# A change to a kernel

A Trainium2 kernel in Tile. Each change is traced through the code before it is run; then its result is given, and at the end why.

## The inputs

From the reference program:

~~~python
D_MODEL = 1024
BATCH = 1
SEQ = 256
DEPTH = 1
N_HEADS_ATTN = 8
HEAD_DIM = 64
ATTN_WIDTH = N_HEADS_ATTN * HEAD_DIM
MOBA_BLOCK = 256
MOBA_TOPK = 3
Q_CHUNK = 32
ROPE_THETA = 500000.0
ROT_DIM = HEAD_DIM // 4
CONV_WIDTH = 512
CONV_K = 3
N_BRANCH = 2
IN_COLS = 3 * ATTN_WIDTH + 3 * CONV_WIDTH + N_BRANCH * D_MODEL
N_GROUPS = 4
EXPERTS_PER_GROUP = 8
N_EXPERTS = N_GROUPS * EXPERTS_PER_GROUP
TOPK_IN_GROUP = 2
D_EXPERT = 512
MOE_BLOCK = 128
N_MOD = 6
EPS = 1e-6
PLE_DIM = 256
HG_HEADS = 4
HG_DK = 128
HG_DV = 128
HG_KW = HG_HEADS * HG_DK
HG_VW = HG_HEADS * HG_DV
HG_CHUNK = 64
FOX_HEADS = 8
FOX_DH = 64
FOX_W = FOX_HEADS * FOX_DH
FOX_BLOCK = 128
D_FF = ((-(-8 * D_MODEL // 3) + 255) // 256) * 256
OFF_HG_Q = 0
OFF_HG_F = OFF_HG_Q + HG_KW
OFF_HG_I = OFF_HG_F + HG_KW
OFF_HG_G = OFF_HG_I + HG_VW
OFF_FOX_Q = OFF_HG_G + HG_VW
OFF_FOX_K = OFF_FOX_Q + FOX_W
OFF_FOX_V = OFF_FOX_K + FOX_W
OFF_FOX_F = OFF_FOX_V + FOX_W
OFF_GATE = OFF_FOX_F + FOX_HEADS
def setup_inputs(seed=0):
    out = dict(first_inputs(seed))
    for name, value in second_inputs(seed + 1).items():
        if name != "x":
            out[name + "_2"] = value
    return out
def setup_inputs(seed=0):
    import zlib
    import numpy as np
    out = dict(_drawn_inputs(seed))
    spreads = {}
    factors = {'g_norm1': 4.88,
     'g_norm2': 12.185,
     'g_q': 38.724,
     'g_k': 33.949,
     'conv_b': 37.905,
     'b_rg': 200.0,
     'b_re': 64.0,
     'norm_mix_g_2': 5.412,
     'hg_lb_logits_2': 8.0,
     'hg_onorm_g_2': 31.927,
     'fox_q_norm_g_2': 168.137,
     'fox_k_norm_g_2': 184.277,
     'norm_ffn_g_2': 23.02,
     'norm_ple_g_2': 200.0,
     'p_2': 10.075,
     'w_ple_gate_2': 21.269,
     'w_ple_proj_2': 10.056,
     'fox_f_bias_2': 7.11}
    for name, (base, spread) in spreads.items():
        noise = np.random.default_rng([zlib.crc32(name.encode()), seed]).standard_normal(out[name].shape)
        drawn = base * np.exp(spread * noise) if base else spread * noise
        out[name] = __import__('jax').numpy.asarray(drawn.astype(out[name].dtype))
    for name, factor in factors.items():
        out[name] = (out[name] * factor).astype(out[name].dtype)
    return out
~~~

## The kernel

This version passes the check below. Parts that the changes do not touch are left out, as marked.

~~~python
from contextlib import ExitStack
import numpy as np
import concourse.bass as bass
import concourse.tile as tile
from concourse import mybir
F32 = mybir.dt.float32
F32R = mybir.dt.float32r
BF16 = mybir.dt.bfloat16
I32 = mybir.dt.int32
AF = mybir.ActivationFunctionType
OP = mybir.AluOpType
AX = mybir.AxisListType
PSUM = bass.MemoryType.PSUM
P = 128
T = 256
D = 1024
NE = 32
CAP = 64
EPS = 1e-6
NEG = -1.0e30
D_FF = 2816
RAW, SPL = 7, 4
RING_KINDS = ["w"] * 4 + ["r"] * RAW + ["s"] * SPL + ["w"] * 2
PLE_AT = 1, 1
RING = len(RING_KINDS)
LN_EXP = "natural_log_exp_and_others"
TABLES = {AF.Ln: LN_EXP, AF.Exp: LN_EXP, AF.Abs: LN_EXP, AF.Sigmoid: "sigmoid_and_others",
          AF.Silu: "silu_and_others"}
INPUTS = [
    "x", "c", "w_ada", "b_ada", "g_norm1", "g_norm2", "w_in", "g_q", "g_k", "conv_w", "conv_b",
    "w_pa", "w_pb", "w_o", "w_rg", "b_rg", "w_re", "b_re", "w1", "w3", "w2", "p_2",
    "norm_mix_g_2", "w_in_2", "hg_lb_logits_2", "hg_onorm_g_2", "fox_f_bias_2",
    "fox_q_norm_g_2", "fox_k_norm_g_2", "w_branch_a_2", "w_branch_b_2", "w_out_2",
    "norm_ffn_g_2", "w_ffn_gate_2", "w_ffn_up_2", "w_ffn_down_2", "norm_ple_g_2",
    "w_ple_gate_2", "w_ple_proj_2",
]
def shape_constants():
    parts, at = [], {}
    def put(name, a):
        a = np.asarray(a, np.float32).reshape(P, -1)
        at[name] = (sum(q.shape[1] for q in parts), a.shape[1])
        parts.append(a)
    i = np.arange(P)
    put("ident", np.eye(P))
    put("every32", (i % 32 == 0).astype(np.float32))
    put("causal", np.where(i[None, :] <= i[:, None], 0.0, NEG))
    put("before", (i[:, None] < i[None, :]).astype(np.float32))
    pos = np.arange(T, dtype=np.float32)
    inv = (np.float32(500000.0) ** (-np.arange(0, 16, 2, dtype=np.float32) / np.float32(16)))
    ang = (pos[:, None] * inv[None, :].astype(np.float32)).astype(np.float32)
    cos, sin = np.cos(ang).reshape(2, P, 8), np.sin(ang).reshape(2, P, 8)
# ... lines 52 to 62 left out
    put("levels", np.tile(lv, (4, 1, 1)))
# ... lines 64 to 68 left out
CONSTS, CONST_AT = shape_constants()
FIRST = sum(CONST_AT["every32"])
class Kernel:
    def __init__(self, ctx, tc, A, out, dbg=None, stop=None):
        self.tc, self.nc, self.A, self.out = tc, tc.nc, A, out
        self.scratch = tc.nc.dram_tensor("scratch", (NE, P, 4), F32, kind="Internal").ap()
        self.dbg = dbg or {}
        self.stop = stop
        pool = lambda name, bufs, **k: ctx.enter_context(tc.tile_pool(name=name, bufs=bufs, **k))
# ... lines 78 to 89 left out
    def raw(self):
        return self.raw_p.tile([P, 2048], F32, tag="raw", name="raw")
    def work(self, name="w", dt=F32):
        return self.wk.tile([P, 1024], dt, tag="wk", name=name)
    def spare(self, name):
        return self.wk.tile([P, 1024], F32, tag="xs", name=name, bufs=2)
    def half(self, name, dt=F32, n=512):
        return self.hf.tile([P, n], dt, tag="hf", name=name)
    def mm(self, dt=F32):
        return self.ps_mm.tile([P, 512], dt, tag="mm", name="mm")
    def pa(self):
        return self.ps_a.tile([P, 512], F32, tag="pa", name="pa")
    def at(self):
        return self.ps_b.tile([P, 512], F32, tag="pb", name="pb")
    def act(self, out, in_, func, **kw):
        nc, tc = self.nc, self.tc
        kept = mybir.DependencyInfo(mybir.DependencyClass.NoSync, mybir.DependencyReason.DATA)
        if TABLES[func] != self.tables:
            self.tables = TABLES[func]
            load = nc.scalar.preload_act_table_set(self.tables)
            if self.last_act is not None:
                tc.add_manual_dep(load.ins, self.last_act, kept, reason="order of activation tables")
            self.last_act = load.ins.name
        i = nc.scalar.activation(out=out, in_=in_, func=func, **kw)
        if self.last_act is not None:
            tc.add_manual_dep(i.ins, self.last_act, kept, reason="order of activation tables")
        self.last_act = i.ins.name
    def small(self, shape, name, bufs=None, dt=F32):
        return self.sm.tile(shape, dt, tag=name, name=name, **({"bufs": bufs} if bufs else {}))
    def c(self, name):
        o, n = CONST_AT[name]
        return self.cst[:, o:o + n]
    def dump(self, name, ap, dst=None):
        if name in self.dbg:
            self.nc.sync.dma_start(dst(self.dbg[name]) if dst else self.dbg[name], ap)
    def load_cols(self, W, c0, nk, ncol):
        return self.load_rows(W, 0, nk, c0, ncol)
    def load_rows(self, W, k0, nk, c0, ncol, ahead=False):
        key = (W.tensor.name, W.offset, k0, nk, c0, ncol)
        if key in self.loaded:
            return self.loaded.pop(key)
        r = self.raw()
        v = r[:, :nk * ncol].rearrange("p (k c) -> p k c", k=nk)
        self.nc.sync.dma_start(
            v, W[k0 * P:(k0 + nk) * P, c0:c0 + ncol].rearrange("(k p) c -> p k c", p=P))
        if ahead:
            self.loaded[key] = v
        return v
    def split_w(self, v):
        nc = self.nc
        a, b = v.shape[1], v.shape[2]
        hi = self.spl_p.tile([P, a, b], F32R, tag="hi", name="hi")
        lo = self.spl_p.tile([P, a, b], F32R, tag="lo", name="lo")
        nc.scalar.activation(out=hi, in_=v, func=AF.Copy)
        nc.vector.tensor_tensor(out=lo, in0=v, in1=hi.bitcast(F32), op=OP.subtract)
        return hi, lo
    def split_x(self, src, hi, lo):
        nc = self.nc
        nc.scalar.activation(out=hi, in_=src, func=AF.Copy)
        nc.vector.tensor_tensor(out=lo, in0=src, in1=hi.bitcast(F32), op=OP.subtract)
    def mm3(self, out, l, r, first, last, skip=False):
        nc = self.nc
        (lh, ll), (rh, rl) = l, r
        kw = {"skip_group_check": True} if skip else {}
        nc.tensor.matmul(out, lh, rh, start=first, stop=False, **kw)
        nc.tensor.matmul(out, lh, rl, start=False, stop=False, **kw)
        nc.tensor.matmul(out, ll, rh, start=False, stop=last, **kw)
    def stat(self, W, cols, xT, nk, consume):
        wide = 2048 // nk
        for c0 in range(cols[0], cols[1], wide):
            v = self.load_cols(W, c0, nk, min(wide, cols[1] - c0))
            for o in range(0, v.shape[2], 256):
                j = (c0 + o - cols[0]) // 256
                yield from self.stat_unit(v[:, :, o:o + 256], xT, nk, lambda ps: consume(j, ps))
    def stat_unit(self, v, xT, nk, consume):
        sub = 1024 // nk
        ps = self.mm()
        parts = {}
        for h in range(2):
            c = h * 128 // sub
            if c not in parts:
                parts[c] = self.split_w(v[:, :, c * sub:(c + 1) * sub])
            hi, lo = parts[c]
            o = (h * 128) % sub
            for k in range(nk):
                self.mm3(ps[:, h * 256:(h + 1) * 256], (hi[:, k, o:o + 128], lo[:, k, o:o + 128]), xT(k),
                         k == 0, k == nk - 1)
            if h == 1:
                consume(ps)
            yield
    def moving(self, W, c0, xT, nk, consume, split=()):
        split = list(split)
        ps = [self.mm(), self.mm()]
        for k0 in range(0, nk, 4):
            v = None if split else self.load_rows(W, k0, 4, c0, 512)
            last = k0 + 4 == nk
            parts = [self.split_w(v[:, s:s + 2, :]) for s in (0, 2)] if last else None
            order = [(t, s) for t in range(2) for s in (0, 2)] if last else [(t, s) for s in (0, 2) for t in range(2)]
            for i, (t, s) in enumerate(order):
                if not last and t == 0:
                    hi, lo = split.pop(0) if v is None else self.split_w(v[:, s:s + 2, :])
                elif last:
                    hi, lo = parts[s // 2]
# ... lines 193 to 199 left out
                if i % 2:
                    yield
    @staticmethod
    def weave(main, side, pace=1.0):
        due = 0.0
        for _ in main:
            due += pace
            while due >= 1.0:
                next(side, None)
                due -= 1.0
        for _ in side:
            pass
    @staticmethod
    def run_all(*gens):
        for g in gens:
            for _ in g:
                pass
# ... lines 217 to 229 left out
    def square_sum(self, ss, t, h, x=None):
        sq = self.half("sq")
        self.nc.scalar.activation(out=sq, in_=(x or self.xres)[t][:, h * 512:(h + 1) * 512], func=AF.Square,
                                  accum_out=ss[:, t, h:h + 1])
    def row_rstd(self, ss):
        s = self.small([P, 2], "rss2")
        self.nc.vector.tensor_tensor(out=s, in0=ss[:, :, 0], in1=ss[:, :, 1], op=OP.add)
        return self.rstd(s, D, [P, 2])
    def sums(self):
        return self.small([P, 2, 2], "rss")
    def operands(self, name="hT"):
        hi = [self.work(name + "h", F32R) for _ in range(2)]
        lo = [self.work(name + "l", F32R) for _ in range(2)]
        def xT(k):
            s = slice((k % 4) * 256, (k % 4) * 256 + 256)
            return hi[k // 4][:, s], lo[k // 4][:, s]
        return xT
# ... lines 247 to 262 left out
    def rstd_rows(self, r, name):
        nc = self.nc
        ps = self.at()
        for t in range(2):
            nc.tensor.matmul(ps[:, t * P:(t + 1) * P], r[:, t:t + 1].to_broadcast([P, P]), self.c("ident"),
                             start=True, stop=True)
        R = self.half(name)[:, 0:T]
        nc.scalar.activation(out=R, in_=ps[:, 0:T], func=AF.Copy)
        return R.unsqueeze(1).to_broadcast([P, 2, T])
    def first_norm(self):
# ... lines 273 to 284 left out
        for q0 in (0, 2):
            turned = []
            for q in (q0, q0 + 1):
# ... lines 288 to 293 left out
                turned.append(ps.rearrange("p (k t) -> p k t", k=2))
            yield
            for q, p3 in enumerate(turned):
                d = self.xnT[q0 // 2][:, 2 * q:2 * q + 2, :]
                if q == 0:
                    nc.vector.tensor_copy(d, p3)
                else:
                    nc.scalar.activation(out=d, in_=p3, func=AF.Copy)
            yield
    def modulate(self, ks, scale, shift, xT):
        nc = self.nc
        for k in ks:
            hi, lo = xT(k)
            x = self.xnT[k // 4][:, k % 4]
            f = self.half("hTf")[:, 0:T]
            nc.scalar.activation(out=hi, in_=x, func=AF.Identity, scale=scale[:, k:k + 1], bias=shift[:, k:k + 1])
            nc.vector.tensor_scalar(out=f, in0=x, scalar1=scale[:, k:k + 1], scalar2=shift[:, k:k + 1],
                                    op0=OP.mult, op1=OP.add)
            nc.vector.tensor_tensor(out=lo, in0=f, in1=hi.bitcast(F32), op=OP.subtract)
    def rows_of(self, name, groups, queue):
        n = sum(g[2] for g in groups)
        vec = self.const.tile([n, P], F32, name=name)
        o = 0
        for label, a, m in groups:
            a = a[0] if len(a.shape) == 3 else a
            queue.dma_start(vec[o:o + m], a.rearrange("a (k p) -> (a k) p", p=P))
            self.vat[label] = name, o, m
            o += m
        return vec
    def to_cols(self, name, vec):
        n = vec.shape[0]
        ps = self.at()
        self.nc.tensor.transpose(ps[:, :n], vec, self.c("ident")[:n, :n])
        self.cols[name] = self.const.tile([P, n], F32, name=name + "c")
        self.nc.vector.tensor_copy(self.cols[name], ps[:, :n])
    def consts(self):
        nc, A = self.nc, self.A
        self.vat, self.cols = {}, {}
        self.cin = self.const.tile([P, 8], F32, name="cin")
        nc.scalar.dma_start(self.cin, A["c"].rearrange("a (p k) -> (a p) k", k=8))
        self.cst = self.const.tile([P, CONSTS.shape[1]], F32, name="cst")
        nc.scalar.dma_start(self.cst[:, 0:FIRST], A["consts"][:, 0:FIRST])
        self.vec1 = self.rows_of("vec1", [("b1", A["b_ada"][:, 0:2048], 16), ("g_norm1", A["g_norm1"], 8)], nc.scalar)
        self.xres = [self.const.tile([P, D], F32, name=f"xres{t}") for t in range(2)]
# ... lines 338 to 340 left out
        sc = self.const.tile([P, 8], F32, name="silu_c")
        self.act(out=sc, in_=self.cin, func=AF.Silu)
        self.cb = self.const.tile([P, 8, 32], F32, name="cb")
        nc.vector.tensor_copy(self.cb, sc.unsqueeze(2).to_broadcast([P, 8, 32]))
    def consts_next(self):
        nc, A = self.nc, self.A
        self.wrt = self.const.tile([P, 8, 64], F32, name="wrt")
        nc.vector.memset(self.wrt, 0.0)
        nc.sync.dma_start(self.cst[:, FIRST:], A["consts"][:, FIRST:])
        self.gqk = self.const.tile([P, 2, 64], F32, name="gqk")
        self.gfx = self.const.tile([P, 2, 64], F32, name="gfx")
        self.gon = self.const.tile([P, 128], F32, name="gon")
        self.brt = self.const.tile([P, 36], F32, name="brt")
        self.fbias = self.const.tile([8, 1], F32, name="fbias")
        def spread(dst, name, n):
            nc.sync.dma_start(dst, A[name].to_broadcast([P, n]))
# ... lines 357 to 370 left out
    def consts_late(self):
        nc = self.nc
        tile_ = lambda name: self.const.tile([P, P], BF16, name=name)
        self.mask, self.identb, self.bef, self.one = (tile_(n) for n in ("maskb", "identb", "bef", "oneb"))
        self.to_cols("vec2", self.vec2)
        self.gn2c = self.col("g_norm2")
        self.lbs = self.lower_bound()
        nc.vector.tensor_scalar(out=self.gfx[:, 0], in0=self.gfx[:, 0], scalar1=0.125, scalar2=None, op0=OP.mult)
        nc.vector.tensor_copy(self.mask, self.c("causal"))
        nc.vector.tensor_copy(self.identb, self.c("ident"))
        nc.vector.tensor_copy(self.bef, self.c("before"))
        nc.vector.memset(self.one, 1.0)
    def col(self, name):
        tile_, o, n = self.vat[name]
        return self.cols[tile_][:, o:o + n]
    def ada_load(self, j):
        w = self.A["w_ada"][0].rearrange("(p k) c -> p k c", k=8)
        out = []
        for half in range(2):
            v = self.raw().rearrange("p (k c) -> p k c", k=4)
            self.nc.sync.dma_start(v, w[:, 4 * half:4 * half + 4, 512 * j:512 * j + 512])
            out.append(v)
        return out
    def ada_product(self, v):
        nc = self.nc
        ps = self.pa()
        for half in range(2):
            for g in range(4):
                nc.tensor.matmul(ps[32 * g:32 * g + 32], self.cb[:, 4 * half + g, :], v[half][:, g, :],
                                 start=half == 0, stop=half == 1, tile_position=(0, 32 * g))
            yield
        row = self.half("adarow")
        nc.vector.tensor_copy(row, ps)
        self.ada_row = row
    def ada_cols(self, j, row, cols):
        nc = self.nc
        ps = self.at()
        for m in range(4):
            nc.tensor.matmul(ps[:, m:m + 1], row[:, m * P:(m + 1) * P], self.c("every32"), start=True, stop=True)
        o = 4 * (j % 6)
        nc.vector.tensor_tensor(out=cols[:, 4 * (j % 2):4 * (j % 2) + 4], in0=ps[:, 0:4],
                                in1=self.col("b1" if j < 4 else "b2")[:, o:o + 4], op=OP.add)
    def ada(self, j, cols=None, rows=None):
        nc = self.nc
        if rows is not None:
            b = self.half("brow")
            nc.gpsimd.dma_start(b, self.A["b_ada"][:, 512 * j:512 * j + 512].to_broadcast([P, 512]))
        self.run_all(self.ada_product(self.ada_load(j)))
        if cols is not None:
            self.ada_cols(j, self.ada_row, cols)
        else:
            ps = self.at()
            nc.tensor.matmul(ps, self.c("every32").to_broadcast([P, P]), self.ada_row, start=True, stop=True)
            nc.vector.tensor_tensor(out=rows[:, 512 * (j % 2):512 * (j % 2) + 512], in0=ps, in1=b, op=OP.add)
    def head_norm(self, ps, gain, dst, rms=None):
        nc = self.nc
        sq = self.half("hsq")
        nc.scalar.activation(out=sq, in_=ps, func=AF.Square, **({} if rms is None else {"scale": rms}))
        ss = self.small([P, 8], "hss")
        nc.vector.tensor_reduce(out=ss, in_=sq.rearrange("p (h d) -> p h d", h=8), axis=AX.X, op=OP.add)
# ... lines 431 to 450 left out
    def att_prep(self, qk, crow=None):
# ... lines 452 to 457 left out
        if crow is None:
            kT = self.work("kT").rearrange("p (h t) -> p h t", h=4)
            key = lambda h: kT[:, h // 2, :]
        else:
            kz = [self.work("kz").rearrange("p (h t) -> p h t", h=4) for _ in range(2)]
            for i, z in enumerate(kz):
# ... lines 464 to 471 left out
        def put(dst, p4, s, z):
            nc.vector.tensor_copy(dst[0:64, 0:4:2, s], p4[0:64, 2 * z:2 * z + 2])
            nc.scalar.activation(out=dst[64:128, 1:4:2, s], in_=p4[64:128, 2 * z:2 * z + 2], func=AF.Copy)
        for t in range(2):
            s = slice(t * P, (t + 1) * P)
            for half in range(2):
# ... lines 478 to 485 left out
                elif crow is None:
                    nc.vector.tensor_copy(kT[:, :, s], p4)
                else:
                    for z in range(2):
                        put(kz[z], p4, s, z)
                yield
    def attention(self, qk, vt, crow=None, ccol=None):
        nc = self.nc
        ident = self.c("ident")
        yield from self.att_prep(qk, crow)
        qz, key = self.att_q, self.att_key
        mx, nb, sm, rs = (self.small([P, 2, 8], n, 2) for n in ("a_mx", "a_nb", "a_sm", "a_rs"))
        units = [(0, range(0, 4)), (0, range(4, 8))] + [(1, range(2 * i, 2 * i + 2)) for i in range(4)]
        def scores(i):
            t, hs = units[i]
            L = P * (t + 1)
            ps = self.pa()
            pv = ps.rearrange("p (h s) -> p h s", h=len(hs))
            for i, h in enumerate(hs):
                o = pv[:, i, :]
                nc.tensor.matmul(o, qz[h // 4][:, h % 4, t * P:(t + 1) * P], key(h)[:, 0:L], start=True, stop=True)
                nc.tensor.matmul(o[:, L - P:L], self.identb, self.mask, start=False, stop=True,
                                 skip_group_check=True)
            return pv
        def softmax(i, pv):
            t, hs = units[i]
            n = len(hs)
            L = P * (t + 1)
            hsl = slice(hs[0], hs[0] + n)
            nc.vector.tensor_reduce(out=mx[:, t, hsl], in_=pv, axis=AX.X, op=OP.max)
            if ccol is None:
                nc.vector.tensor_scalar(out=nb[:, t, hsl], in0=mx[:, t, hsl], scalar1=-0.125, scalar2=None,
                                        op0=OP.mult)
                scale = 0.125
            else:
                cc = ccol[:, t, hsl]
                nc.vector.tensor_tensor(out=mx[:, t, hsl], in0=mx[:, t, hsl], in1=cc, op=OP.add)
# ... lines 523 to 533 left out
        def turn(pr):
            ps = self.at()
            pt = self.half("a_pt")
            for b in range(4):
                nc.tensor.transpose(ps[:, b * P:(b + 1) * P], pr[:, b * P:(b + 1) * P], ident)
            nc.scalar.activation(out=pt, in_=ps, func=AF.Copy)
            return pt
# ... lines 541 to 543 left out
            ps = self.at()
            o = ps[:, 0:n * 64].rearrange("p (j t) -> p j t", j=n // 2)
            for i, h in enumerate(hs):
                e = 64 * (h % 2)
                for k in range(t + 1):
                    c = i * P * (t + 1) + k * P
                    nc.tensor.matmul(o[e:e + 64, i // 2, :], vt[:, k, 64 * h:64 * h + 64], pt[:, c:c + P],
                                     start=k == 0, stop=k == t)
            s = slice(t * P, (t + 1) * P)
            j = hs[0] // 2
            self.split_x(o, self.att_hi[:, j:j + n // 2, s], self.att_lo[:, j:j + n // 2, s])
        sc = scores(0)
        yield
        for i in range(6):
            nx = scores(i + 1) if i < 5 else None
            pr = softmax(i, sc)
            yield
            pt = turn(pr)
            yield
            values(i, pt)
            yield
            sc = nx
    def att_new(self):
        hi = self.work("ath", F32R).rearrange("p (k t) -> p k t", k=4)
        lo = self.work("atl", F32R).rearrange("p (k t) -> p k t", k=4)
        self.att_hi, self.att_lo = hi, lo
        return lambda k: (hi[:, k, :], lo[:, k, :])
    def merge(self, gate, Wa, ya, Wb, yb):
        nc = self.nc
        mh = [self.work("mh", F32R) for _ in range(2)]
        ml = [self.work("ml", F32R) for _ in range(2)]
        wa = wb = None
        for j in range(4):
            sig = [gate(br, j) for br in range(2)]
            if j % 2 == 0:
                wa = self.load_cols(Wa, j * 256, 4, 512)
                wb = self.load_cols(Wb, j * 256, 4, 512)
            o = (j % 2) * 256
            for w, y, s in ((wb, yb, sig[1]), (wa, ya, sig[0])):
                def cons(ps):
                    nc.vector.tensor_tensor(out=s, in0=ps, in1=s, op=OP.mult)
                self.run_all(self.stat_unit(w[:, :, o:o + 256], y, 4, cons))
            nc.vector.tensor_tensor(out=sig[0], in0=sig[0], in1=sig[1], op=OP.add)
            d = slice((j % 2) * 512, (j % 2) * 512 + 512)
            self.split_x(sig[0], mh[j // 2][:, d], ml[j // 2][:, d])
        def xT(k):
            s = slice((k % 4) * 256, (k % 4) * 256 + 256)
            return mh[k // 4][:, s], ml[k // 4][:, s]
        return xT
    def start(self, w_in, sc1, sh1, hT, proj):
        nc = self.nc
        w = {2: self.ada_load(2), 0: self.ada_load(0)}
        v = [self.load_rows(w_in, 0, 4, 512 * i, 512) for i in range(2)]
        for j in (3, 1):
            w[j] = self.ada_load(j)
        for i in range(2):
            self.load_rows(w_in, 4, 4, 512 * i, 512, ahead=True)
        def scale(h, row):
            k = slice(4 * h, 4 * h + 4)
            self.ada_cols(2 + h, row, sc1)
            nc.vector.scalar_tensor_tensor(out=sc1[:, k], in0=sc1[:, k], scalar=1.0, in1=self.col("g_norm1")[:, k],
                                           op0=OP.add, op1=OP.mult)
        self.to_cols("vec1", self.vec1)
        norm = self.first_norm()
        self.run_all(self.ada_product(w[2]))
        scale(0, self.ada_row)
        a = self.ada_product(w[0])
        next(a)
        next(norm)
        next(norm)
        self.run_all(a)
        q = proj(0, [self.split_w(v[0][:, s:s + 2]) for s in (0, 2)])
        self.ada_cols(0, self.ada_row, sh1)
        next(norm)
        self.modulate((0, 1), sc1, sh1, hT)
        next(q)
        self.modulate((2, 3), sc1, sh1, hT)
        next(q)
        next(norm)
        k = proj(1, [self.split_w(v[1][:, s:s + 2]) for s in (0, 2)])
        a, b = self.ada_product(w[3]), self.ada_product(w[1])
        self.run_all(a)
        row = self.ada_row
        self.run_all(b)
        scale(1, row)
        self.ada_cols(1, self.ada_row, sh1)
        self.modulate((4, 5, 6, 7), sc1, sh1, hT)
        for _ in range(2):
            next(k)
        return q, k
    def block1(self):
        nc, A = self.nc, self.A
        w_in = A["w_in"][0]
        col = lambda n: self.const.tile([P, 8], F32, name=n)
# ... lines 638 to 647 left out
        self.consts_late()
        self.run_all(*proj)
        self.run_all(self.moving(w_in, 1024, hT, 8,
                                 lambda t, ps: nc.scalar.activation(out=vt[:, t], in_=ps, func=AF.Copy)))
        for t in range(2):
            self.rope(t, qk[t])
            self.dump("qk1", qk[t], lambda d: d[t])
        ya = self.att_new()
        ybh = self.work("ybh", F32R)
        ybl = self.work("ybl", F32R)
        cv = {}
        def conv(j, ps):
            i, m = divmod(j, 2)
            if i == 0:
                cv["x", m] = self.half("cx")
                nc.scalar.activation(out=cv["x", m], in_=ps, func=AF.Copy)
            elif i == 1:
                u = self.half("cu", n=516).rearrange("p (j t) -> p j t", j=2)
                nc.vector.memset(u[:, :, 0:2], 0.0)
                nc.vector.tensor_tensor(out=u[:, :, 2:258], in0=ps.rearrange("p (j t) -> p j t", j=2),
                                        in1=cv["x", m].rearrange("p (j t) -> p j t", j=2), op=OP.mult)
                y = self.half("cy")
                for jj in range(2):
                    k = 2 * m + jj
                    s = slice(jj * 256, jj * 256 + 256)
                    w = [self.col("conv_w")[:, 4 * q + k:4 * q + k + 1] for q in range(3)]
                    nc.vector.tensor_scalar(out=y[:, s], in0=u[:, jj, 0:256], scalar1=w[0], scalar2=None, op0=OP.mult)
                    for q in (1, 2):
                        nc.vector.scalar_tensor_tensor(out=y[:, s], in0=u[:, jj, q:q + 256], scalar=w[q],
                                                       in1=y[:, s], op0=OP.mult, op1=OP.add)
                cv["y", m] = y
            else:
                y = cv["y", m]
                for jj in range(2):
                    k = 2 * m + jj
                    s = slice(jj * 256, jj * 256 + 256)
                    nc.vector.scalar_tensor_tensor(out=y[:, s], in0=y[:, s],
                                                   scalar=self.col("conv_b")[:, k:k + 1], in1=ps[:, s],
                                                   op0=OP.add, op1=OP.mult)
                d = slice(m * 512, m * 512 + 512)
                self.split_x(y, ybh[:, d], ybl[:, d])
        yb = lambda k: (ybh[:, k * 256:(k + 1) * 256], ybl[:, k * 256:(k + 1) * 256])
        row = {n: self.work(n) for n in ("ga1", "ga2")}
        self.ga2 = row["ga2"]
        conv_at = [(0, 0), (1, 2), (2, 1)]
        ada = [(4, dict(rows=row["ga1"])), (5, dict(rows=row["ga1"])), (6, dict(cols=self.sh2c)),
               (7, dict(cols=self.sh2c)), (8, dict(cols=self.sc2c)), (9, dict(cols=self.sc2c)),
               (10, dict(rows=row["ga2"])), (11, dict(rows=row["ga2"]))]
        def main():
            n = 0
            for i, b in conv_at:
                for j in range(2):
                    c0 = 1536 + 512 * b + 256 * j
                    yield from self.stat(w_in, (c0, c0 + 256), hT, 8, lambda _, ps: conv(2 * i + j, ps))
                    if (i, j) == PLE_AT:
                        yield from self.ple_proj()
                    for jj, kw in ada[n:n + (2 if n >= 4 else 1)]:
                        self.ada(jj, **kw)
                        n += 1
                        yield
        self.weave(main(), self.attention(qk, vt), 1.2)
        self.router_weights()
        def gate(br, j):
            v = self.load_cols(w_in, 3072 + br * D + j * 256, 8, 256)
            s = self.half("sig")
            self.run_all(self.stat_unit(v, hT, 8, lambda ps: self.act(out=s, in_=ps, func=AF.Sigmoid)))
            return s
        mT = self.merge(gate, A["w_pa"][0], ya, A["w_pb"][0], yb)
        ga1 = row["ga1"]
        ss = self.sums()
        self.x1 = [self.work("x1") for _ in range(2)]
        x1T = [self.spare("x1T") for _ in range(2)]
        for h in range(2):
            for k0 in (0, 4):
                self.load_rows(A["w_o"][0], k0, 4, 512 * h, 512, ahead=True)
        self.fetch_experts(4)
        for h in range(2):
            s = slice(h * 512, h * 512 + 512)
            def fin(t, ps):
                tmp = self.half("res")
                nc.vector.tensor_tensor(out=tmp, in0=ps, in1=ga1[:, s], op=OP.mult)
                x1 = self.x1[t]
                nc.vector.tensor_tensor(out=x1[:, s], in0=self.xres[t][:, s], in1=tmp, op=OP.add)
                ps = self.at()
                for j in range(4):
                    nc.tensor.transpose(ps[:, j * P:(j + 1) * P], x1[:, h * 512 + j * P:h * 512 + (j + 1) * P],
                                        self.c("ident"))
                self.square_sum(ss, t, h, self.x1)
                d = x1T[h].rearrange("p (j t) -> p j t", j=4)[:, :, t * P:(t + 1) * P]
                nc.vector.tensor_copy(d, ps.rearrange("p (j t) -> p j t", j=4))
                nc.gpsimd.tensor_copy(self.xres[t][:, s], x1[:, s])
            self.run_all(self.moving(A["w_o"][0], 512 * h, mT, 8, fin))
        for t in range(2):
            self.dump("x1", self.x1[t], lambda d: d[t])
        self.rstd2 = self.const.tile([P, 2], F32, name="rstd2")
        nc.vector.tensor_copy(self.rstd2, self.row_rstd(ss))
        self.router(x1T, self.rstd2)
    def router_weights(self):
        nc = self.nc
        self.g2c = g = self.const.tile([P, 8], F32, name="g2c")
        nc.vector.scalar_tensor_tensor(out=g, in0=self.sc2c, scalar=1.0, in1=self.gn2c, op0=OP.add,
                                       op1=OP.mult)
        ps = self.at()
        for k in range(8):
            nc.tensor.matmul(ps[:, 0:36], self.sh2c[:, k:k + 1].to_broadcast([P, P]), self.wrt[:, k, 0:36], start=k == 0,
                             stop=k == 7)
        nc.vector.tensor_tensor(out=self.brt, in0=ps[:, 0:36], in1=self.brt, op=OP.add)
        nc.vector.tensor_tensor(out=self.wrt, in0=self.wrt, in1=g.unsqueeze(2).to_broadcast([P, 8, 64]), op=OP.mult)
    def router(self, x1T, r):
# ... lines 757 to 765 left out
        self.lg = self.const.tile([P, 2, 36], F32, name="lg")
# ... lines 767 to 771 left out
    def routing(self):
# ... lines 773 to 775 left out
        t_ = lambda name, shape, dt=F32: self.const.tile(shape, dt, name=name)
        B = lambda a, n: a.unsqueeze(2).to_broadcast([P, 2, n])
        gl = lg[:, :, 0:4]
        def first_max(val, n, tag):
            m = t_("m" + tag, [P, 2])
            v.tensor_reduce(out=m, in_=val, axis=AX.X, op=OP.max)
            oh = t_("oh" + tag, [P, 2, n])
            v.tensor_tensor(out=oh, in0=val, in1=B(m, n), op=OP.is_equal)
            v.tensor_tensor(out=oh, in0=oh, in1=self.c(f"down{n}").unsqueeze(1).to_broadcast([P, 2, n]), op=OP.mult)
            f = t_("f" + tag, [P, 2])
            v.tensor_reduce(out=f, in_=oh, axis=AX.X, op=OP.max)
            v.tensor_tensor(out=oh, in0=oh, in1=B(f, n), op=OP.is_equal)
            return m, oh
# ... lines 789 to 845 left out
    def fetch_experts(self, n):
        while len(self.expert_q) < n and self.expert_next < len(self.expert_order):
# ... lines 848 to 857 left out
            for j, tag in enumerate(("hi", "lo")):
                if kind == "w":
                    v = self.work("ew").rearrange("p (k c) -> p k c", k=2)
                else:
                    v = self.spl_p.tile([P, 2, 512], F32, tag=tag, name=tag)
# ... lines 863 to 865 left out
    def expert_tile(self):
        v = self.expert_q.pop(0)
        self.fetch_experts(RING)
        return v
    def plan_experts(self):
        A = self.A
        self.expert_q, self.expert_order, self.expert_next = [], [], 0
        for e in range(0, NE, 2):
            for W, k0, c0 in ((A["w1"], 0, 0), (A["w1"], 4, 0), (A["w3"], 0, 0), (A["w3"], 4, 0), (A["w2"], 0, 0),
                              (A["w2"], 0, 512)):
                for i in range(2):
                    self.expert_order.append((W[0][e + i, k0 * P:(k0 + 4) * P], c0))
    def gather(self, E, X):
        nc = self.nc
        for k0 in (0, 4):
            ps = self.pa() if k0 else self.at()
            for k in range(k0, k0 + 4):
                o = ps[:, (k - k0) * P:(k - k0 + 1) * P]
                for t in range(2):
                    nc.tensor.matmul(o, self.x1[t][:, k * P:(k + 1) * P], E[:, t], start=t == 0, stop=t == 1)
                if k % 2:
                    nc.scalar.activation(out=X(k), in_=o, func=AF.Identity, scale=self.g2c[:, k:k + 1],
                                         bias=self.sh2c[:, k:k + 1])
                else:
                    nc.vector.tensor_scalar(out=X(k), in0=o, scalar1=self.g2c[:, k:k + 1],
                                            scalar2=self.sh2c[:, k:k + 1], op0=OP.mult, op1=OP.add)
    def moe(self):
# ... lines 893 to 895 left out
        X = self.moe_in(0)
        for e in range(0, NE, 2):
# ... lines 898 to 900 left out
            E = self.half("moeE")[:, 0:T].rearrange("p (t c) -> p t c", t=2)
# ... lines 902 to 907 left out
            if e + 2 < NE:
                X = self.moe_in(e + 2)
            self.moe_down(hid, ET, ws)
    def moe_in(self, e):
        Er = self.half("moeEr")[:, 0:T].rearrange("p (t c) -> p t c", t=2)
        for t in range(2):
            for i in range(2):
                self.nc.vector.tensor_scalar(out=Er[:, t, i * CAP:(i + 1) * CAP], in0=self.c("iota")[:, 0:CAP],
                                             scalar1=self.slot[:, t, e + i:e + i + 1], scalar2=self.rstd2[:, t:t + 1],
                                             op0=OP.is_equal, op1=OP.mult)
        X = self.spare("moeX").rearrange("p (k c) -> p k c", k=8)
        self.gather(Er, lambda k: X[:, k])
        return X
    def moe_back(self, e, E):
# ... lines 922 to 927 left out
        ET = self.half("moeET", F32R)[:, 0:T]
# ... lines 929 to 970 left out
    def scatter(self, ET, yh, yl, sl):
        nc = self.nc
        for t in range(2):
            ps = self.pa()
            nc.tensor.matmul(ps, ET[:, t * P:(t + 1) * P], yh, start=True, stop=False)
            nc.tensor.matmul(ps, ET[:, t * P:(t + 1) * P], yl, start=False, stop=True)
            nc.vector.tensor_tensor(out=self.xres[t][:, sl], in0=self.xres[t][:, sl], in1=ps, op=OP.add)
    def moe_overflow(self):
        nc, tc = self.nc, self.tc
        cnt = nc.values_load(self.maxcnt[0:1, 0:1], min_val=0, max_val=T)
        with tc.If(cnt > CAP):
            sw = self.half("ov_sw")[:, 0:4 * NE].rearrange("p (e j) -> p e j", j=4)
            for t in range(2):
                nc.vector.tensor_copy(sw[:, :, t], self.slot[:, t])
                nc.vector.tensor_copy(sw[:, :, 2 + t], self.We[:, t])
            nc.sync.dma_start(self.scratch.rearrange("e p j -> p e j"), sw)
            with tc.For_i(0, NE, 1) as e:
                self.overflow_expert(e)
    def overflow_expert(self, e):
        nc, A = self.nc, self.A
        col = self.small([P, 4], "ov_col")
        nc.sync.dma_start(col, self.scratch[bass.ds(e, 1)].rearrange("a p j -> p (a j)"))
        def piece(W, k, c0):
            v = self.half("ov_w")
            nc.sync.dma_start(v, W[bass.ds(e, 1), k * P:(k + 1) * P, c0:c0 + 512].rearrange("a p c -> p (a c)"))
            return v
        for off in (CAP, CAP + P):
# ... lines 998 to 1005 left out
            X = [self.half("ov_X").rearrange("p (k j) -> p k j", k=4) for _ in range(2)]
# ... lines 1007 to 1010 left out
            ET = self.half("ov_ET", F32R)
# ... lines 1012 to 1044 left out
    def block2(self):
        nc, A = self.nc, self.A
# ... lines 1047 to 1053 left out
        r = self.const.tile([P, 2], F32, name="rstd3")
        nc.vector.tensor_copy(r, self.row_rstd(ss))
        R = self.rstd_rows(r, "rrow")
# ... lines 1057 to 1059 left out
        def eat_q(j, ps):
            s = slice(j * 512, j * 512 + 512)
            a = self.half("hgq_")
            nc.vector.tensor_tensor(out=three(a), in0=three(ps), in1=R, op=OP.mult)
            self.act(out=qs[:, s], in_=a, func=AF.Sigmoid)
            nc.vector.tensor_tensor(out=qs[:, s], in0=a, in1=qs[:, s], op=OP.mult)
        def eat_f(j, ps):
            s = slice(j * 512, j * 512 + 512)
            nc.vector.tensor_tensor(out=three(fs[:, s]), in0=three(ps), in1=R, op=OP.mult)
            self.act(out=fs[:, s], in_=fs[:, s], func=AF.Sigmoid)
        self.run_all(self.stat(w, (512, 1024), hT, 8, eat_f), self.stat(w, (0, 512), hT, 8, eat_q))
        qk = [self.work("fqk") for _ in range(2)]
        vt = self.work("fvt").rearrange("p (t c) -> p t c", t=2)
        hg = {}
        def fox_in():
            for i in range(2):
                yield from self.moving(w, 2048 + 512 * i, hT, 8, lambda t, ps: self.head_norm(
                    ps, self.gfx[:, i], qk[t][:, 512 * i:512 * i + 512], r[:, t:t + 1]))
            hg["c"] = self.fox_decay(w, hT, R)
            yield from self.moving(w, 3072, hT, 8, lambda t, ps: nc.scalar.activation(
                out=vt[:, t], in_=ps, func=AF.Copy, scale=r[:, t:t + 1]))
        self.weave(fox_in(), self.hgrn_scores(qs, fs, self.lbs, hg), 1.0)
# ... lines 1082 to 1084 left out
        crow, ccol = hg["c"]
        yb = self.att_new()
        ya = {}
        def rest_in():
            for c0, d in ((1024, vi), (1536, sg)):
                yield from self.moving(w, c0, hT, 8, lambda t, ps: nc.scalar.activation(
                    out=d[:, t], in_=ps, func=AF.Copy, scale=r[:, t:t + 1]))
            for br in range(2):
                for j in range(4):
                    g = gates[2 * br + j // 2][:, (j % 2) * 512:(j % 2) * 512 + 512]
                    c0 = 3592 + br * D + j * 256
                    yield from self.stat(w, (c0, c0 + 256), hT, 8,
                                         lambda _, ps: nc.vector.tensor_tensor(out=three(g), in0=three(ps), in1=R,
                                                                               op=OP.mult))
        def chains():
            att = self.attention(qk, vt, crow, ccol)
            for _ in range(12):
                next(att)
                yield
            o = yield from self.hgrn_out(hg, vi, sg)
            yield from att
            yield from self.hgrn_gate(o, sg, ya)
        self.weave(rest_in(), chains(), 1.25)
        for g in gates:
            self.act(out=g, in_=g, func=AF.Sigmoid)
        mT = self.merge(lambda br, j: gates[2 * br + j // 2][:, (j % 2) * 512:(j % 2) * 512 + 512],
                        A["w_branch_a_2"][0], ya["x"], A["w_branch_b_2"][0], yb)
        hT = self.operands("fT")
        ss = self.sums()
        self.residual(A["w_out_2"][0], mT, hT, ss)
        for t in range(2):
            self.dump("x3", self.xres[t], lambda d: d[t])
        hT, r = self.ffn(hT, self.row_rstd(ss))
        for h in range(2):
            s = slice(h * 512, h * 512 + 512)
            def fin(t, ps):
                g = self.half("res")
                self.act(out=g, in_=ps, func=AF.Sigmoid, scale=r[:, t:t + 1])
                nc.vector.tensor_tensor(out=g, in0=g, in1=self.proj[t][:, s], op=OP.mult)
                nc.vector.tensor_tensor(out=g, in0=g, in1=self.xres[t][:, s], op=OP.add)
                nc.sync.dma_start(self.out[0, t * P:(t + 1) * P, s], g)
            self.run_all(self.moving(A["w_ple_gate_2"][0], 512 * h, hT, 8, fin))
    def residual(self, W, xT, hT, ss):
        nc = self.nc
        for h in range(2):
            s = slice(h * 512, h * 512 + 512)
            def fin(t, ps):
                nc.vector.tensor_tensor(out=self.xres[t][:, s], in0=self.xres[t][:, s], in1=ps, op=OP.add)
                if t == 1:
                    self.turned(hT, h, self.col("norm_ffn_g_2"))
                self.square_sum(ss, t, h)
            self.run_all(self.moving(W, 512 * h, xT, 8, fin))
    def lower_bound(self):
        nc = self.nc
        l = self.col("hg_lb_logits_2").rearrange("p (a h) -> p a h", a=2)
        m = self.const.tile([P, 4], F32, name="lbm")
        nc.vector.tensor_tensor(out=m, in0=l[:, 0], in1=l[:, 1], op=OP.max)
        e = self.const.tile([P, 2, 4], F32, name="lbe")
# ... lines 1143 to 1147 left out
        lb = self.const.tile([P, 2, 4], F32, name="lb")
# ... lines 1149 to 1151 left out
    def hgrn_scores(self, qs, fs, lb, out):
# ... lines 1153 to 1167 left out
        self.dump("b", b)
        yield
        qp = [self.work("qp") for i in range(2)]
        kp = [self.work("kp") for i in range(2)]
# ... lines 1172 to 1174 left out
        S = [self.pa() for _ in range(2)]
# ... lines 1176 to 1180 left out
        ST = [self.work("ST") for _ in range(2)]
        acc = self.half("hgacc")[:, 0:256].rearrange("p (g t) -> p g t", g=8)
        def diag(l, kk, qq):
            d = self.at()
            for h in range(4):
                self.hg_diag(d, h, kk, qq)
            d = d[:, 0:256].rearrange("p (g t) -> p g t", t=32)
            mask = lv[:, l].unsqueeze(1).to_broadcast([P, 8, 32])
            if l == 0:
                v.tensor_tensor(out=acc, in0=d, in1=mask, op=OP.mult)
            else:
                tmp = self.half("hgtmp")[:, 0:256].rearrange("p (g t) -> p g t", g=8)
                v.tensor_tensor(out=tmp, in0=d, in1=mask, op=OP.mult)
                nc.gpsimd.tensor_tensor(out=acc, in0=acc, in1=tmp, op=OP.add)
        sd = [ST[0][:, 0:512], ST[0][:, 512:1024]]
        s01 = ST[1][:, 0:512]
        for li, m in enumerate((128, 64, 32, 16, 8, 4, 2, 1)):
# ... lines 1198 to 1207 left out
            nc.gpsimd.tensor_tensor(out=kv[:, :, 0, :], in0=kv[:, :, 0, :], in1=view(kf)[:, :, 0, :], op=OP.mult)
            yield
            if m == 128:
                S01 = self.at()
# ... lines 1212 to 1229 left out
        diag(5, kf, qs)
        yield
        for i in range(2):
            for r in range(4):
# ... lines 1234 to 1236 left out
    def hgrn_out(self, hg, vi, sg):
# ... lines 1238 to 1241 left out
        for t in range(2):
# ... lines 1243 to 1259 left out
            o_.append(o)
            yield
        return o_
    def hgrn_gate(self, o_, sg, out):
# ... lines 1264 to 1267 left out
        for t in range(2):
# ... lines 1269 to 1276 left out
            self.split_x(ps.rearrange("p (h t) -> p h t", h=4), hh[:, :, t * P:(t + 1) * P], hl[:, :, t * P:(t + 1) * P])
            yield
        out["x"] = lambda k: (hh[:, k, :], hl[:, k, :])
    def hg_diag(self, d, h, kk, qq):
        for i in range(2):
            for r in range(4):
                c = h * 256 + i * P + r * 32
                self.nc.tensor.matmul(d[32 * r:32 * r + 32, (i * 4 + h) * 32:(i * 4 + h) * 32 + 32], kk[:, c:c + 32],
                                      qq[:, c:c + 32], start=True, stop=True, skip_group_check=True,
                                      tile_position=(0, 32 * r))
    def fox_decay(self, w, hT, R):
# ... lines 1288 to 1312 left out
        ccol = self.const.tile([P, 2, 8], F32, name="fox_cc")
# ... lines 1314 to 1319 left out
    def ple_proj(self):
        nc, A = self.nc, self.A
        p = self.half("p_in").rearrange("p (t d) -> p t d", t=2)
        nc.gpsimd.dma_start(p, A["p_2"][0, 0].rearrange("(t p) d -> p t d", p=P))
        ps = self.at()
        for k in range(2):
            for t in range(2):
                nc.tensor.transpose(ps[:, k * 256 + t * P:k * 256 + (t + 1) * P], p[:, t, k * P:(k + 1) * P],
                                    self.c("ident"))
        ph, pl = self.half("p_h", F32R), self.half("p_l", F32R)
        self.split_x(ps, ph, pl)
        self.proj = [self.const.tile([P, D], F32, name=f"proj{t}") for t in range(2)]
        v = self.load_rows(A["w_ple_proj_2"][0], 0, 2, 0, D)
        w = [self.split_w(v[:, k:k + 1]) for k in range(2)]
        for t in range(2):
            for h in range(2):
                hs = slice(h * 512, h * 512 + 512)
                ps = self.mm()
                for k in range(2):
                    s = slice(k * 256 + t * P, k * 256 + (t + 1) * P)
                    self.mm3(ps, (ph[:, s], pl[:, s]), (w[k][0][:, 0, hs], w[k][1][:, 0, hs]), k == 0, k == 1)
                nc.scalar.activation(out=self.proj[t][:, hs], in_=ps, func=AF.Copy)
            yield
    def ffn(self, hT, r):
        nc, A = self.nc, self.A
        R = self.rstd_rows(r, "rrow")
# ... lines 1346 to 1349 left out
        for j in range(nj + 1):
            if j < nj:
                ps = []
                for w in (wg, wu):
                    v = self.load_cols(w, j * 256, 8, 256)
                    self.run_all(self.stat_unit(v, hT, 8, ps.append))
                g = self.half("ffg")
                nc.vector.tensor_tensor(out=g.rearrange("p (j t) -> p j t", j=2),
# ... lines 1358 to 1405 left out
def build(tc, A, out, dbg=None, stop=None):
    with ExitStack() as ctx:
        Kernel(ctx, tc, A, out, dbg, stop).run()
def kernel(**inputs):
# ... lines 1410 to 1414 left out
    A = {n: nc.dram_tensor(n, a.shape, mybir.dt.from_np(a.dtype), kind="ExternalInput").ap()
         for n, a in arrays.items()}
    out = nc.dram_tensor("out", (1, T, D), F32, kind="ExternalOutput").ap()
# ... lines 1418 to 1422 left out
~~~

## The check

Each version is built for the chip and then run in the instruction-level simulator with its race detector on. The run must end, and the outputs must be finite and agree with the reference within bounds. A version can fail by a data race, a semaphore race, a deadlock, NaN or inf, wrong values, a read of memory that it has not written, or a refusal by the build. The simulator fills memory that was never written with NaN and refuses most reads of bytes that still belong to an earlier tile. Tile gives a tile its slot at its first write; tiles of one tag take their slots in the order in which the code first writes them, while other ready work may be reordered; a deadlock over slots is found when the kernel is built. The race detector takes semaphore waits and drains, with what follows from them, as order. Queue order serves between TensorE's matmuls and transposes, except in the row-tile case below; on another engine it does not order a compute instruction's write after an earlier compute instruction's read, whatever the distance. It also counts as data races, when nothing orders them, two engines on one PSUM bank and 32-partition quadrant, reads included; two matmuls from different row tiles of one tiling mode into one bank and quadrant; and two Pool instructions in which different Q7 cores both read or both write the same 16 partitions, the cores being counted from each operand's start partition. A wait on an engine's compute instruction covers its earlier compute instructions. Most reads of SBUF or PSUM bytes last written under another tensor's name are refused, padding included.

## Change 1, to the kernel above

~~~diff
--- before.py
+++ after.py
@@ -21,7 +21,8 @@
 D_FF = 2816
 RAW, SPL = 7, 4
 RING_KINDS = ["w"] * 4 + ["r"] * RAW + ["s"] * SPL + ["w"] * 2
-PLE_AT = 1, 1
+PLE_AT = 0, 1
+ADA_AT = (0,0),(0, 1), (1, 0), (1, 1), (2, 0)
 RING = len(RING_KINDS)
 LN_EXP = "natural_log_exp_and_others"
 TABLES = {AF.Ln: LN_EXP, AF.Exp: LN_EXP, AF.Abs: LN_EXP, AF.Sigmoid: "sigmoid_and_others",
@@ -568,7 +569,7 @@
         lo = self.work("atl", F32R).rearrange("p (k t) -> p k t", k=4)
         self.att_hi, self.att_lo = hi, lo
         return lambda k: (hi[:, k, :], lo[:, k, :])
-    def merge(self, gate, Wa, ya, Wb, yb):
+    def merge(self, gate, Wa, ya, Wb, yb, side=iter(())):
         nc = self.nc
         mh = [self.work("mh", F32R) for _ in range(2)]
         ml = [self.work("ml", F32R) for _ in range(2)]
@@ -583,6 +584,7 @@
                 def cons(ps):
                     nc.vector.tensor_tensor(out=s, in0=ps, in1=s, op=OP.mult)
                 self.run_all(self.stat_unit(w[:, :, o:o + 256], y, 4, cons))
+                next(side, None)
             nc.vector.tensor_tensor(out=sig[0], in0=sig[0], in1=sig[1], op=OP.add)
             d = slice((j % 2) * 512, (j % 2) * 512 + 512)
             self.split_x(sig[0], mh[j // 2][:, d], ml[j // 2][:, d])
@@ -693,17 +695,20 @@
         ada = [(4, dict(rows=row["ga1"])), (5, dict(rows=row["ga1"])), (6, dict(cols=self.sh2c)),
                (7, dict(cols=self.sh2c)), (8, dict(cols=self.sc2c)), (9, dict(cols=self.sc2c)),
                (10, dict(rows=row["ga2"])), (11, dict(rows=row["ga2"]))]
+        def more():
+            for jj, kw in ada:
+                self.ada(jj, **kw)
+                yield
+        more = more()
         def main():
-            n = 0
             for i, b in conv_at:
                 for j in range(2):
                     c0 = 1536 + 512 * b + 256 * j
                     yield from self.stat(w_in, (c0, c0 + 256), hT, 8, lambda _, ps: conv(2 * i + j, ps))
                     if (i, j) == PLE_AT:
                         yield from self.ple_proj()
-                    for jj, kw in ada[n:n + (2 if n >= 4 else 1)]:
-                        self.ada(jj, **kw)
-                        n += 1
+                    if (i, j) in ADA_AT:
+                        next(more)
                         yield
         self.weave(main(), self.attention(qk, vt), 1.2)
         self.router_weights()
@@ -712,7 +717,9 @@
             s = self.half("sig")
             self.run_all(self.stat_unit(v, hT, 8, lambda ps: self.act(out=s, in_=ps, func=AF.Sigmoid)))
             return s
-        mT = self.merge(gate, A["w_pa"][0], ya, A["w_pb"][0], yb)
+        mT = self.merge(gate, A["w_pa"][0], ya, A["w_pb"][0], yb, more)
+        self.run_all(more)
+        self.router_weights()
         ga1 = row["ga1"]
         ss = self.sums()
         self.x1 = [self.work("x1") for _ in range(2)]
~~~

### Trace

1. The hunks, in order.
 - Constants: `PLE_AT` goes from (1, 1) to (0, 1). A new tuple `ADA_AT` holds five pairs.
 - `merge` signature: a new argument `side=iter(())`.
 - `merge` body: `next(side, None)` after each `stat_unit`, two per `j`, eight in all.
 - `block1`: a generator `more` over the eight `ada` jobs. `main` advances it once at each pair in `ADA_AT`. Tiles: `brow` and `adarow` (tag "hf"), `raw` twice, PSUM "pa" and "pb", and `row["ga1"]`, `row["ga2"]`, `self.sh2c`, `self.sc2c`.
 - `block1` after the weave: `merge` gets `more`, then `self.run_all(more)`, then an added `self.router_weights()`. The earlier `self.router_weights()` directly after the weave is a context line and stays.

2. Does `PLE_AT = 0, 1` read anything not yet made? `ple_proj` reads `p_2`, `w_ple_proj_2`, `self.c("ident")` and its own tiles. It writes `p_in`, `p_h`, `p_l` and `self.proj`. `ident` is the first constant and lies below `FIRST`, so `consts` loads it. At (0, 1), `cv["x", 0]` and `cv["x", 1]` are live in "hf". At the old place, (1, 1), the two live tiles were `cv["y", 0]` and `cv["y", 1]`. The number of tiles held across the call is the same, two. The `bufs` of "hf" is in a part left out, but this move does not raise demand.

3. Python binding of `more`. `def more()` is followed by `more = more()`, both in `block1`, so the name ends as a generator. `main` looks it up when it runs, after that assignment. `next(more)` has no default. It is called for (0,0), (0,1), (1,0), (1,1), (2,0), five times against eight jobs, so no StopIteration arises there. This closes.

4. The schedule of the jobs, by hand. The old loop with `n`:
 - (0,0): the slice is `ada[0:1]`, job 4.
 - (0,1): job 5.
 - (1,0): job 6.
 - (1,1): job 7, with `n` now 4.
 - (2,0): the slice is `ada[4:6]`, jobs 8 and 9.
 - (2,1): `ada[6:8]`, jobs 10 and 11.
 All eight had run when the weave ended. The new loop runs job 4 at (0,0), 5 at (0,1), 6 at (1,0), 7 at (1,1), 8 at (2,0), and none at (2,1). When the weave ends, jobs 9, 10 and 11 remain in `more`.

5. What each of these jobs writes. `ada_cols` writes `cols[:, 4 * (j % 2):4 * (j % 2) + 4]`.
 - Jobs 6 and 7: `sh2c[:, 0:4]` and `sh2c[:, 4:8]`, both done.
 - Job 8: `sc2c[:, 0:4]`, done.
 - Job 9: `sc2c[:, 4:8]`, still pending.
 - Jobs 4 and 5: both halves of `ga1`, done.
 - Jobs 10 and 11: `ga2`, pending.

6. Who reads `sc2c` first after the weave? The kept call `self.router_weights()` does, through `nc.vector.scalar_tensor_tensor(out=g, in0=self.sc2c, scalar=1.0, in1=self.gn2c, ...)`. Its `in0` is the whole [P, 8] tile. Is anything written to columns 4:8 before it? The only printed writer of those columns is job 9, which is first advanced by `next(side, None)` inside `merge`, called later in the program. Tile derives dependencies from accesses already traced, so a write issued later cannot be put ahead of this read: it would be a write after a read. Job 8's first write gives the tile its slot, so the build has an address for the read and no slot wait holds it back.

7. Could the tile have been filled when created? The lines between `col = lambda n: self.const.tile([P, 8], F32, name=n)` and `self.consts_late()` are partly left out. The lambda only allocates, and each column group has its own writer in `ada_cols`, with `b_ada` added there rather than a seed. No printed line writes `sc2c[:, 4:8]` beforehand. The printed code therefore shows 4 columns on 128 partitions read without a writer.

8. What follows from that read. `g2c[:, 4:8]` becomes NaN from the fill. `self.wrt` is then multiplied by `g` in place, so rows k = 4..7 of `wrt` become NaN. The second `router_weights` recomputes `g` correctly, but multiplies the same `wrt` again, and NaN stays. Its matmuls over `self.wrt[:, k, 0:36]` sum over k, so `brt` becomes NaN too. The read in step 6 precedes all of this.

9. Apart from NaN, is calling `router_weights` twice harmless? `brt` is updated as `in0=ps[:, 0:36], in1=self.brt, op=OP.add`, and `wrt` as `wrt * g`. Neither is idempotent. The router would see g squared and a bias with two shift contributions, the second already scaled by g. Even with `sc2c` complete, the logits and the expert choice would be wrong. This is a second, later fault with its own certainty.

10. The first `next(side, None)` in `merge` runs job 9, the second job 10, the third job 11. At job 10, "hf" holds `sig` twice plus `brow` and `adarow`. Attention has finished and its tiles can be released. "raw" holds `wa` and `wb` plus two for the load, 4 of `RAW` = 7. No slot cycle appears. `ga2` is complete before `merge` ends, and `self.run_all(more)` then finds nothing left.

11. PSUM in the interleave. `ada_product` takes "pa" and writes four column tiles at `tile_position=(0, 32 * g)`, all in row tile 0. The Trainium skill's PSUM page names different row tiles as the unsafe pair, while these are column tiles on different quadrants. Each group has its own first matmul with `start=half == 0` in its own quadrant, so the written bits do not cross. This closes.

12. The other `merge` call, in `block2`, passes no `side`. The default is an empty iterator and `next(side, None)` returns None on it. Nothing is issued.

13. Weighing. The reuse of slots and the PSUM banks close. The read of `sc2c[:, 4:8]` by the kept `router_weights()` happens on every schedule and comes before the doubled update of `wrt` and `brt`. Its bytes belong to the tile but have no writer yet. The forecast is a failure as a read of unwritten memory, with NaN in `g2c`, `wrt` and `brt` as its visible result. The doubled scaling would be met only after it.

Verdict before the run: it reads memory that it has not written, or goes out of bounds (chance of passing: 2 in 100).

### Result

The version read memory that it had not written, or went out of bounds.

~~~text
RuntimeError: Attempt to read data for sbuf tensor sc2c_101 (id: 16) accessed memory that's partially uninitialized
~~~

## Trying a fix

Step 6 found it: `sc2c_101` is partially uninitialized because the kept `self.router_weights()` reads columns 4:8 before job 9 writes them. Removing that call leaves the later one after `self.run_all(more)`, with all columns ready, and ends the double update of step 9.

~~~diff
--- before.py
+++ after.py
@@ -712,5 +712,4 @@
                         yield
         self.weave(main(), self.attention(qk, vt), 1.2)
-        self.router_weights()
         def gate(br, j):
             v = self.load_cols(w_in, 3072 + br * D + j * 256, 8, 256)
~~~

The only remaining `router_weights` call follows jobs 9 to 11, so `sc2c` is whole and `wrt` and `brt` are updated once, still before `router`. The refused read may have hidden a slot deadlock: `brow` and `adarow` now share "hf" with two live `sig` tiles, and `ga2` gets its slot inside `merge`. The counts look small beside the attention tiles already gone, so a pass is likely. Chance of passing: 88 in 100.

The patched version passed the check.

The pass confirms that the single later `router_weights` call reads a complete `sc2c` and that the tiles of jobs 9 to 11 find slots inside `merge`; the patched version was not run on a chip. The patch cures the fault and adds no waits of its own. It keeps `side`, `more`, `ADA_AT` and `PLE_AT = 0, 1`, and gives up only the early preparation of `g2c`, `wrt` and `brt`. No single hunk was tested alone. The refused read could not have hidden a slot deadlock, as the try feared: such a deadlock is found when the kernel is built, and the message comes from the simulator's run, after the build. The number of "hf" slots stands in lines left out, so the try's estimate of the counts could not be checked against the printed code.

## Why change 1 failed

The deciding rule, that a version can fail by a read of memory that it has not written, comes from the check, and the message applies it. Before the change the early call was protected by the old loop in `main`, which had issued all eight jobs by (2, 1).

A chip would be harmed too, by the code (not run). The early call would multiply `wrt` for k = 4 to 7 by a factor made from stale bytes, and the second call would not undo it.

The trace in hindsight. The forecast of the failure was right. Step 6 decided it, with the job count in step 4, which recounts correctly: five advances, three jobs left.

Step 13 is false where it gives "with NaN in `g2c`, `wrt` and `brt` as its visible result". The visible result was the RuntimeError at the read of `sc2c`, so the NaN chain of step 8 was not run.

Step 7 rested partly on left-out lines of `block1`. The message settles that doubt: part of `sc2c` had no writer.

The second fault of step 9, `wrt` and `brt` updated twice, holds by the code but was not reached. The patched version does not have it, since one call remains. Its pass also bears out step 10, which found no slot cycle for the jobs moved into `merge`.

To carry over. When a change defers jobs that fill a tile piece by piece, list which jobs are still pending at each read of the tile, see whether the read touches the pieces they fill, and check that an old call of the consumer was moved rather than duplicated, above all when it updates its operands in place.
